# A change to a kernel

A Trainium2 kernel in Tile for eight cores. Each change is traced through the code before it is run; then its result is given, and at the end why.

## The inputs

From the reference program:

~~~python
D_MODEL = 1024
BATCH = 1
SEQ = 256
DEPTH = 2
HEAD_DIM = 64
MOBA_HEADS = 4
MOBA_BLOCK = 256
MOBA_TOPK = 3
SWA_Q_HEADS = 4
SWA_KV_HEADS = 2
SWA_WINDOW = 128
DIFF_HEADS = 4
DIFF_V_DIM = 2 * HEAD_DIM
A_Q = MOBA_HEADS * HEAD_DIM
B_Q = SWA_Q_HEADS * HEAD_DIM
B_KV = SWA_KV_HEADS * HEAD_DIM
C_QK = DIFF_HEADS * 2 * HEAD_DIM
C_V = DIFF_HEADS * DIFF_V_DIM
N_BRANCH = 3
SPLIT_SIZES = (A_Q, A_Q, A_Q, B_Q, B_KV, B_KV, C_QK, C_QK, C_V, N_BRANCH * D_MODEL)
IN_COLS = A_Q * 3 + B_Q + 2 * B_KV + 2 * C_QK + C_V + N_BRANCH * D_MODEL
D_FF = 2816
FFN_HALF = 0.5
ROPE_THETA = 10000.0
Q_BLOCK = 128
EPS = 1e-6
NEG = -1e30
kernel_name = "hybrid_moba_swa_diff_macaron"
_drawn_inputs = setup_float32
def setup_float32(seed: int = 0) -> dict:
    key = jax.random.key(0)
    ks = jax.random.split(key, 32)
    L, D, F, dh = DEPTH, D_MODEL, D_FF, HEAD_DIM
    def w(k, shape, fan_in):
        return jax.random.normal(k, shape, jnp.float32) * fan_in ** -0.5
    def gain(k, shape):
        return 1.0 + 0.02 * jax.random.normal(k, shape, jnp.float32)
    def small(k, shape, sc):
        return sc * jax.random.normal(k, shape, jnp.float32)
    return {
        "x": jax.random.normal(ks[0], (BATCH, SEQ, D), jnp.float32),
        "ffn1_norm": gain(ks[1], (L, D)),
        "ffn1_w_gate": w(ks[2], (L, D, F), D),
        "ffn1_w_up": w(ks[3], (L, D, F), D),
        "ffn1_w_down": w(ks[4], (L, F, D), F),
        "mix_norm": gain(ks[5], (L, D)),
        "w_in": w(ks[6], (L, D, IN_COLS), D),
        "moba_q_norm": gain(ks[7], (L, dh)),
        "moba_k_norm": gain(ks[8], (L, dh)),
        "swa_q_norm": gain(ks[9], (L, dh)),
        "swa_k_norm": gain(ks[10], (L, dh)),
        "swa_sinks": small(ks[11], (L, SWA_Q_HEADS), 0.5),
        "diff_q_norm": gain(ks[12], (L, dh)),
        "diff_k_norm": gain(ks[13], (L, dh)),
        "diff_lambda_q1": small(ks[14], (L, dh), 0.1),
        "diff_lambda_k1": small(ks[15], (L, dh), 0.1),
        "diff_lambda_q2": small(ks[16], (L, dh), 0.1),
        "diff_lambda_k2": small(ks[17], (L, dh), 0.1),
        "diff_subln": gain(ks[18], (L, DIFF_V_DIM)),
        "w_branch_a": w(ks[19], (L, A_Q, D), A_Q),
        "w_branch_b": w(ks[20], (L, B_Q, D), B_Q),
        "w_branch_c": w(ks[21], (L, C_V, D), C_V),
        "w_out": w(ks[22], (L, D, D), D),
        "ffn2_norm": gain(ks[23], (L, D)),
        "ffn2_w_gate": w(ks[24], (L, D, F), D),
        "ffn2_w_up": w(ks[25], (L, D, F), D),
        "ffn2_w_down": w(ks[26], (L, F, D), F),
    }
def setup_float32(seed=0):
    import zlib
    import numpy as np
    out = dict(_drawn_inputs(seed))
    spreads = {}
    factors = {'ffn1_norm': 3.959,
     'moba_q_norm': 8.0,
     'moba_k_norm': 8.0,
     'swa_q_norm': 8.0,
     'swa_k_norm': 8.0,
     'swa_sinks': 200.0,
     'diff_q_norm': 5.961,
     'diff_k_norm': 5.378,
     'diff_subln': 14.348,
     'ffn2_norm': 5.393}
    for name, (base, spread) in spreads.items():
        noise = np.random.default_rng([zlib.crc32(name.encode()), seed]).standard_normal(out[name].shape)
        drawn = base * np.exp(spread * noise) if base else spread * noise
        out[name] = __import__('jax').numpy.asarray(drawn.astype(out[name].dtype))
    for name, factor in factors.items():
        out[name] = (out[name] * factor).astype(out[name].dtype)
    return out
def setup_inputs():
    return {k: jnp.asarray(v).astype(jnp.bfloat16) for k, v in setup_float32(0).items()}
~~~

## The kernel

This version passes the check below. Parts that the changes do not touch are left out, as marked.

~~~python
import math
import numpy as np
from concourse import mybir
import concourse.bass as bass
A = mybir.ActivationFunctionType
OP = mybir.AluOpType
AX = mybir.AxisListType
F32, F16, BF, I32 = mybir.dt.float32, mybir.dt.float16, mybir.dt.bfloat16, mybir.dt.int32
G = [list(range(8))]
CORES = ("core_a", "core_b", "hbm")
MAGIC = 1597463007.0
def input_shard_spec():
# ... lines 13 to 21 left out
def _constants():
# ... lines 23 to 27 left out
    uni = np.zeros((128, 128 + 128 + 64 + 64), np.float32)
    uni[:, 0:128] = np.eye(128)
    uni[:, 128:256] = cs
    uni[:, 256:320] = np.concatenate([np.eye(64), np.eye(64)], 0)
    uni[:, 320:352], uni[:, 352:384] = -cs[:, 32:64], -cs[:, 96:128]
    per = np.zeros((8, 128, 64 + 16), np.float32)
    mask = np.zeros((8, 128, 2, 2, 256), np.float32)
    q = np.arange(128)[:, None]
    k = np.arange(256)[None]
    for c in range(8):
        swa, par = c >= 4, c % 2
        per[c, par * 64 + np.arange(64), np.arange(64)] = 1.0
        per[c, :, 64] = float(swa)
        per[c, :, 65] = float(not swa)
        per[c, 0:64, 66] = 1.0
        per[c, 64:, 67] = -1.0
        if swa:
            per[c, :, 68 + c - 4] = 1.0
        per[c, :, 72] = 0.0 if swa else -1e30
        for h in range(2):
            qa = h * 128 + q
            ok = (k <= qa) & ((qa - k < 128) if swa else True)
            mask[c, :, h, 0] = np.where(ok, 0.0, -1e30)
            qc = h * 128 + par * 64 + (q % 64)
            mask[c, :, h, 1] = np.where(k <= qc, 0.0, -1e30)
    return uni, per, mask.reshape(8, 128, 1024)
class Step:
    def __init__(self, eng, cost, deps, fn, lat, t0, bank):
        self.eng, self.cost, self.fn, self.lat, self.t0, self.bank = eng, cost, fn, lat, t0, bank
        self.deps = [d for d in deps if d is not None]
class Order:
    def __init__(self):
        self.steps = []
    def add(self, eng, cost, deps, fn, lat=0.14, t0=0.0, bank=None):
        s = Step(eng, cost, deps, fn, lat, t0, bank)
        s.n = len(self.steps)
        self.steps.append(s)
        return s
    def emit(self, plan, warm, nc_):
        if plan is None:
            import json
            print("JSON", json.dumps([[s.eng, s.cost, s.lat, s.t0, s.bank or "", [d.n for d in s.deps], s.half if hasattr(s, "half") else 0] for s in self.steps]))
            plan = [(s.n, 0, s.eng in ("EITHER", "ACT")) for s in self.steps]
        for n, fill, on_act in plan:
            s = self.steps[n]
            for i in range(fill):
                warm()
            n0 = len(nc_.cur_bb.bb.instructions)
# ... lines 76 to 82 stand in the diff
    V, S, GP, PE, SY = nc.vector, nc.scalar, nc.gpsimd, nc.tensor, nc.sync
    uni_np, per_np, mask_np = _constants()
    uni_d = nc.inline_tensor(uni_np, name="c_uni")
    per_d = nc.inline_tensor(per_np, name="c_per")
    idb_d = nc.inline_tensor(np.eye(128).astype(mybir.dt.np(BF)), name="c_idb")
    mask_d = nc.inline_tensor(mask_np.astype(mybir.dt.np(BF)), name="c_mask")
    pid = SY.partition_id()
    S.preload_act_table_set("natural_log_exp_and_others")
    x = ins["x"]
    pool = tc.sbuf_pool(name="w", bufs=1)
    w1 = tc.sbuf_pool(name="w1", bufs=1)
    psum = tc.psum_pool(name="ps", bufs=1)
    with pool as pool, w1 as w1, psum as psum:
        bank0a = psum.tile([128, 512], F32, name="bank0A")
        def bank(n):
            if n == "0A":
                return bank0a[:, 0:384]
            return psum.tile([128, 512], F32, name="bank" + n, tag="bank" + n)
        def st(shape, dt, name):
            return pool.tile(shape, dt, name=name)
        idb = st([128, 128], BF, "idb")
        uni = st([128, 384], F32, "uni")
        per = st([128, 80], F32, "per")
        xo = st([32, 1024], BF, "xo")
        grow = st([48, 128], BF, "grow")
        subl = st([128, 2], BF, "subl")
        S.dma_start(out=idb[:], in_=idb_d[:, :])
        for i, n in enumerate(["ffn1_norm", "mix_norm", "ffn2_norm"]):
            S.dma_start(out=grow[i * 16:(i + 1) * 16, :], in_=ins[n][:, :].rearrange("l (c p) -> (l c) p", p=128))
        for h in range(2):
            SY.dma_start(out=xo[h * 16:(h + 1) * 16, :], in_=x[0, bass.ds(pid * 16 + h * 128, 16), :])
        W = [dict(), dict()]
        finals = []
        issued = []
# ... lines 117 to 132 stand in the diff
                both = st([128, 8192], BF, f"wgu{f}")
                finals.append(both)
                gu = [both[:, k * 3072:(k + 1) * 3072].rearrange("p (c n) -> p c n", c=8) for k in range(2)]
            else:
                gu = [st([128, 8, 384], BF, f"w{m}{l}{f}") for m in "gu"]
            w = W[l][f] = dict(
                g=gu[0],
                u=gu[1],
                d=st([128, 3, 1024], BF, f"wd{l}{f}"),
            )
            gd = ins[f + "_w_gate"][l].rearrange("(c p) n -> p c n", p=128)
            ud = ins[f + "_w_up"][l].rearrange("(c p) n -> p c n", p=128)
            dd = ins[f + "_w_down"][l]
            GP.memset(w["g"][:, :, 352:384], 0.0)
            GP.memset(w["u"][:, :, 352:384], 0.0)
            for m, src in (("g", gd), ("u", ud)):
                for a in (0, 4):
                    wload(w[m][:, a:a + 4, 0:352], src[:, a:a + 4, :], (l, f, m), 2.82)
            for j in range(2):
                wload(w["d"][:, j, :], dd[j * 128:(j + 1) * 128, :], (l, f, "d"), 2.0)
            wload(w["d"][0:96, 2, :], dd[256:352, :], (l, f, "d"), 1.5)
        def load_mix(l):
            w = W[l]
            w["qkv"] = st([128, 8, 576], BF, f"wqkv{l}")
            w["gate"] = st([128, 8, 3, 128], BF, f"wgate{l}")
            w["bab"] = st([64, 8, 128], BF, f"wbab{l}")
            w["bc"] = st([128, 4, 128], BF, f"wbc{l}")
            w["out"] = st([128, 1024], BF, f"wo{l}")
            wi = ins["w_in"][l].rearrange("(c p) n -> p c n", p=128)
            hd = pid // 2
            swa = pid // 4
            srcs = [
                (0, 128, hd * 128 + 1280), (128, 128, hd * 128 + 1792),
                (256, 64, pid * 64 + swa * 512),
                (320, 64, pid * 64 * (1 - swa) + 256 + swa * (768 + (hd - 2) * 64)),
                (384, 64, pid * 64 * (1 - swa) + 512 + swa * (640 + (hd - 2) * 64)),
                (448, 128, hd * 128 + 2304),
            ]
            for o, n, s in srcs:
                for a in ((0, 4) if n > 64 else (0,)):
                    b = a + 4 if n > 64 else 8
                    wload(w["qkv"][:, a:b, o:o + n], wi[:, a:b, bass.ds(s, n)], (l, "mix", "qkv"), -1.0)
            for i in range(3):
                for a in (0, 4):
                    wload(w["gate"][:, a:a + 4, i, :], wi[:, a:a + 4, bass.ds(pid * 128 + 2816 + i * 1024, 128)], (l, "mix", "gate"), -1.0)
            wload(w["bab"][:, 0:4, :], ins["w_branch_a"][l].rearrange("(r p) n -> p r n", p=64), (l, "mix", "br"), -0.5)
            wload(w["bab"][:, 4:8, :], ins["w_branch_b"][l].rearrange("(r p) n -> p r n", p=64), (l, "mix", "br"), -0.5)
# ... lines 180 to 199 stand in the diff
        load_mix(1)
        load_ffn(1, "ffn2")
        ones = st([128, 128], BF, "ones")
        V.memset(ones[:], 1.0)
        c60 = st([128, 1], F32, "c60")
        V.memset(c60[:], 60.0)
        eps = st([128, 1], F32, "eps")
        V.memset(eps[:], 1e-6)
        def warm():
            PE.matmul(bank0a[:, 384:512], lhsT=ones[:], rhs=ones[:], start=True, stop=True)
        for i in range(36):
            warm()
        gps = bank("0A")
        PE.matmul(gps[:, 0:48], lhsT=grow[0:48, :], rhs=idb[0:48, 0:48], start=True, stop=True)
        gT = st([128, 50], F32, "gT")
        S.activation(out=gT[:, 0:48], in_=gps[:, 0:48], func=A.Copy)
        xT = [st([128, 8, 16], F32, f"xT{h}") for h in range(2)]
        for h in range(2):
            xps = bank("0B") if h == 0 else bank("1B")
            for c in range(8):
                PE.matmul(xps[:, c * 16:(c + 1) * 16], lhsT=xo[:, c * 128:(c + 1) * 128], rhs=idb[0:32, h * 16:h * 16 + 16], start=True, stop=True)
            V.tensor_copy(out=xT[h][:].rearrange("p c t -> p (c t)"), in_=xps[:, 0:128])
        idt = st([128, 128], F16, "id16")
        sel16 = st([128, 64], F16, "sel16")
        gsub = st([128, 2], F32, "gsub")
        CG, SG, coef, sinkc = {}, {}, {}, {}
        def small_tables():
            V.tensor_copy(out=idt[:], in_=idb[:])
            for l in range(2):
                V.tensor_scalar(out=gsub[:, l:l + 1], in0=subl[:, l:l + 1], scalar1=0.2 + 0.6 * math.exp(-0.3 * l), scalar2=None, op0=OP.mult)
            V.tensor_copy(out=sel16[:], in_=per[:, 0:64])
        def rope_tables(l):
            sflag, mflag = per[:, 64:65], per[:, 65:66]
            g6 = w1.tile([128, 6, 64], F32, name=f"g6_{l}", tag="g6")
            for d, s in ((0, 4), (2, 5)):
                GP.tensor_scalar(out=g6[:, d:d + 2], in0=gb[:, s:s + 1, l].to_broadcast([128, 2, 64]), scalar1=0.125 if d == 0 else 1.0, scalar2=None, op0=OP.mult)
            g6t = w1.tile([128, 2, 64], F32, name=f"g6t{l}", tag="g6t")
            for d, m, s in ((4, 0, 2), (5, 1, 3)):
                GP.tensor_scalar(out=g6[:, d], in0=gb[:, s, l], scalar1=sflag, scalar2=None, op0=OP.mult)
                GP.tensor_scalar(out=g6t[:, d - 4], in0=gb[:, m, l], scalar1=mflag, scalar2=None, op0=OP.mult)
            GP.tensor_tensor(out=g6[:, 4:6], in0=g6[:, 4:6], in1=g6t[:], op=OP.add)
            GP.tensor_scalar(out=g6[:, 4], in0=g6[:, 4], scalar1=0.125, scalar2=None, op0=OP.mult)
            for h in range(2):
                cg = CG[l, h] = st([128, 6, 2, 32], F16 if l else F32, f"cg{l}{h}")
                sg = SG[l, h] = st([128, 6, 2, 32], F16 if l else F32, f"sg{l}{h}")
                cos = uni[:, 128 + h * 64:128 + h * 64 + 32]
                sin = (uni[:, 320 + h * 32:352 + h * 32], uni[:, 128 + h * 64 + 32:128 + h * 64 + 64])
                g4 = g6[:].rearrange("p g (a d) -> p g a d", a=2)
# ... lines 248 to 250 left out
        def scalars(l):
# ... lines 252 to 254 left out
            for i in range(2):
                V.tensor_tensor(out=lp[:, i], in0=lb[:, 2 * i, l], in1=lb[:, 2 * i + 1, l], op=OP.mult)
            V.tensor_reduce(out=ls[:], in_=lp[:], axis=AX.X, op=OP.add)
            S.activation(out=ls[:], in_=ls[:], func=A.Exp)
            cf = st([128, 1], F32, f"cf{l}")
            V.scalar_tensor_tensor(out=cf[:], in0=ls[:, 0:1], scalar=li, in1=ls[:, 1:2], op0=OP.add, op1=OP.subtract)
            V.scalar_tensor_tensor(out=cf[:], in0=cf[:], scalar=per[:, 67:68], in1=per[:, 66:67], op0=OP.mult, op1=OP.add)
# ... lines 262 to 265 left out
            V.tensor_tensor(out=s4[:], in0=sk[:, l], in1=per[:, 68:72], op=OP.mult)
            V.tensor_reduce(out=sv[:], in_=s4[:], axis=AX.X, op=OP.add)
            V.tensor_scalar(out=sb[:], in0=sv[:], scalar1=1.0, scalar2=per[:, 72:73], op0=OP.mult, op1=OP.add)
# ... lines 269 to 274 left out
        class Half:
# ... lines 276 to 280 left out
            def add(self, eng, cost, deps, fn, lat=0.14, t0=0.0, bank=None):
                s = od.add(eng, cost, deps, fn, lat, t0, bank and f"{self.h}{bank}")
                s.half = self.h
                return s
            def bank(self, b):
                return bank(f"{self.h}{b}")
            def copy(self, n, deps, out, in_, bank, lat=0.14):
                def fn(on_act):
                    if on_act:
                        S.activation(out=out(), in_=in_(), func=A.Copy)
                    else:
                        V.tensor_copy(out=out(), in_=in_())
                return self.add("EITHER", (act(n), dve(n)), deps, fn, lat, bank=bank)
            def tile(self, shape, dt, name, tag=None):
                return w1.tile(shape, dt, name=f"{name}_{self.h}", tag=f"{tag or name}_{self.h}")
        def gather(H, *sends):
            h = H.h
            dsts = [w1.tile([t.shape[0], 8, t.shape[1]], t.dtype, name=f"ag{i}_{h}", tag=f"ag{i}_{h}") for i, t in enumerate(sends)]
            with tc.collective(replica_groups=G, shared_outs=[d[:] for d in dsts], sems=1, stream=f"s{h}") as cc:
                (recv,) = cc.sems
                inc = 0
                for d, t in zip(dsts, sends):
                    inc += cc.remote_dma_broadcast_einops(d[:], t, remote_sem=recv, repeat="R p f -> S p R f")
                cc.wait_inc(recv, inc, acquire=[d[:] for d in dsts])
            return dsts
        def alltoall(H, send, F, dt):
            dst = w1.tile([128, 8, F], dt, name=f"aa{H.h}", tag=f"aa{H.h}")
            with tc.collective(replica_groups=G, shared_outs=[dst[:]], sems=1, stream=f"s{H.h}") as cc:
                (recv,) = cc.sems
                inc = cc.remote_dma_broadcast_einops(dst[:], send, remote_sem=recv, rearrange="R p S f -> S p R f")
                cc.wait_inc(recv, inc, acquire=[dst[:]])
            return dst
        def exchange(H, size, deps, fn):
            p = H.add(PO, 0.3, deps, fn, lat=0.3)
            return H.add("DMA", size, [p], lambda: None, lat=0.45)
        def add_rsqrt(H, src, shape, scale, tag, dep, key, bank=None):
            n = int(np.prod(shape[1:]))
            def ln():
                y = H.T[key] = H.tile(shape, F32, "ry" + tag)
                S.activation(out=y[:], in_=src(), func=A.Ln, scale=scale, bias=eps[:])
            def ex():
                y = H.T[key]
                S.activation(out=y[:], in_=y[:], func=A.Exp, scale=-0.5)
            a = H.add(AC, act(n) + 0.04, [dep], ln, bank=bank)
            return a, H.add(AC, act(n), [a], ex)
        def add_norm(H, l, ni, hl, tmaj):
            h, T = H.h, H.T
            def sq():
                t = T["sq"] = H.tile([128, 8, 16], BF, "sq")
                S.activation(out=t[:], in_=xT[h][:], func=A.Square)
            def xg():
                t = T["xg"] = H.tile([128, 8, 16], F32, "xg")
                gcol = gT[:, ni * 16 + l * 8: ni * 16 + l * 8 + 8]
                V.tensor_tensor(out=t[:], in0=xT[h][:], in1=gcol.unsqueeze(2).to_broadcast([128, 8, 16]), op=OP.mult)
            def ss():
                sp = T["sp"] = H.bank("B")
                for c in range(8):
                    PE.matmul(sp[:, 0:16], lhsT=ones[:], rhs=T["sq"][:, c, :], start=(c == 0), stop=(c == 7))
            a = H.add(AC, act(128), H.x, sq, t0=5.0 + 0.7 * h)
            b = H.add(DV, dve(128), H.x, xg, t0=5.0 + 0.7 * h)
            c = H.add(PEe, 0.25, [a] + H.readers["B"], ss)
            d, e = add_rsqrt(H, lambda: T["sp"][:, 0:16], [128, 16], 1.0 / 1024, "n", c, "rn", "B")
            H.readers["B"] = [d]
            nx = 2 if hl else 1
            def scale():
                rb = T["rn"][:].unsqueeze(1).to_broadcast([128, 8, 16])
                if tmaj:
                    t = T["snd"] = H.tile([128, 16, 8, nx], F16, f"xs{nx}t", f"xs{nx}")
                    parts = [t[:, :, :, k].rearrange("p t c -> p c t") for k in range(nx)]
                else:
                    t = T["snd"] = H.tile([128, nx, 8, 16], F16, f"xs{nx}", f"xs{nx}")
                    parts = [t[:, k] for k in range(nx)]
                if not hl:
                    V.tensor_tensor(out=parts[0], in0=T["xg"][:], in1=rb, op=OP.mult)
                    return
                xn = H.tile([128, 8, 16], F32, "xn", "qsq")
                V.tensor_tensor(out=xn[:], in0=T["xg"][:], in1=rb, op=OP.mult)
                V.tensor_copy(out=parts[0], in_=xn[:])
                V.tensor_tensor(out=parts[1], in0=xn[:], in1=parts[0], op=OP.subtract)
            def send():
                t = T["snd"][:].rearrange("p a b c -> p (a b c)")
                d = gather(H, t)[0][:]
                if tmaj:
                    v = d.rearrange("p r (t c k) -> p (r t) c k", c=8, k=nx)
                    T["xs"] = [v[:, :, :, k] for k in range(nx)]
                else:
# ... lines 367 to 372 stand in the diff
            dt = F32 if hp else F16
            def down(n, b, c0, nc_):
                def f():
                    ps = T["dn", n] = H.bank(b)
                    for cc_ in range(nc_):
                        c = c0 + cc_
                        for k in range(KT):
                            PE.matmul(ps[:, cc_ * 128:(cc_ + 1) * 128], lhsT=lhs(k, c), rhs=rhs(k), start=(k == 0), stop=(k == KT - 1))
                return f
            def evac(n, c0, nc_):
                def out():
                    if "send" not in T:
                        T["send"] = w1.tile([128, 8, 8, 16], dt, name=f"send{h}", tag=f"send{h}")
                    return T["send"][:].rearrange("p r c t -> p c r t")[:, c0:c0 + nc_]
                def in_():
                    return T["dn", n][:, 0:nc_ * 128].rearrange("p (c r t) -> p c r t", c=nc_, r=8)
                return out, in_
            prev, ev = None, []
            for n, (b, c0, nc_) in enumerate((("C", 0, 3), ("D", 3, 3), ("B", 6, 2))):
                prev = H.add(PEe, 0.068 * nc_ * KT, [prev] + deps + H.readers[b], down(n, b, c0, nc_))
                e = H.copy(128 * nc_, [prev] + ev[:1], *evac(n, c0, nc_), b)
                ev.append(e)
                H.readers[b] = [e]
            def send():
                T["aa"] = alltoall(H, T.pop("send")[:].rearrange("p r c t -> p r (c t)"), 128, dt)
            x = exchange(H, 1.46 if hp else 0.73, ev, send)
            if hp:
                def red():
                    r = T["red"] = H.tile([128, 128], F32, "red", "qk")
                    V.tensor_reduce(out=r[:], in_=T["aa"][:].rearrange("p s f -> p f s"), axis=AX.X, op=OP.add)
                r = H.add(DV, dve(1024), [x], red)
            else:
                def red():
                    rp = T["red"] = H.bank("A")
                    for s in range(8):
                        PE.matmul(rp[:, 0:128], lhsT=idt[:], rhs=T["aa"][:, s, :], start=(s == 0), stop=(s == 7))
                r = H.add(PEe, 0.068 * 8, [x] + H.readers["A"], red)
            def upd():
                xf = xT[h][:].rearrange("p c t -> p (c t)")
                V.scalar_tensor_tensor(out=xf, in0=T["red"][:, 0:128], scalar=coef, in1=xf, op0=OP.mult, op1=OP.add)
            u = H.add(DV, dve(128), [r] + H.x, upd, bank=None if hp else "A")
            if not hp:
                H.readers["A"] = [u]
            H.x = [u]
        def add_sigmoid(H, z, n, tag, dep, bank, keep):
            T = H.T
            ztag = {"f0": "qt1", "f1": "qsq"}.get(tag)
            def clamp():
                T["z" + tag] = H.tile([128, n], F32, "z" + tag, ztag)
                V.tensor_scalar(out=T["z" + tag][:], in0=z(), scalar1=-60.0, scalar2=None, op0=OP.max)
            def clamp2(on_act):
# ... lines 424 to 427 left out
                S.activation(out=t[:], in_=z(), func=A.Relu, bias=c60[:])
            def e1():
                T["s" + tag] = H.tile([128, n], F32, "s" + tag, {"f0": "qt2", "f1": "sg"}.get(tag))
                S.activation(out=T["s" + tag][:], in_=T["z" + tag][:], func=A.Exp, scale=-1.0, **({"bias": c60[:]} if T.get("relu" + tag) else {}))
            def ln():
                S.activation(out=T["s" + tag][:], in_=T["s" + tag][:], func=A.Ln, bias=1.0)
            def e2():
                S.activation(out=T["s" + tag][:], in_=T["s" + tag][:], func=A.Exp, scale=-1.0)
# ... lines 436 to 490 left out
        def add_qkv(H, l, hp, kv):
# ... lines 492 to 497 left out
                def f():
                    t = T["pq", 0] = H.bank("A")
                    k_, tot = 0, 8 * nx
                    for c in range(8):
                        for k in range(nx):
                            PE.matmul(t[:, 0:256], lhsT=T["xs"][k][:, :, c], rhs=w["qkv"][:, c, 0:256], start=(k_ == 0), stop=(k_ == tot - 1))
                            k_ += 1
# ... lines 505 to 516 left out
            def sq(p, n):
                def f():
                    t = T["qsq", p] = H.tile([128, n, 64], F32, f"qsq{p}", "qsq" if p == 0 else "qsqb")
                    S.activation(out=t[:], in_=T["pq", p][:, 0:64 * n].rearrange("p (g d) -> p g d", g=n), func=A.Square)
                return f
            def ssum(p, n):
                def f():
                    t = T["qss", p] = H.tile([128, n], F32, f"qss{p}")
                    V.tensor_reduce(out=t[:], in_=T["qsq", p][:], axis=AX.X, op=OP.add)
                return f
            def t1(p, n):
                def f():
                    if p == 0 or ("qt1" not in T) or T["qt1l"] != l:
                        T["qt1"], T["qt1l"] = H.tile([128, 6, 2, 32], d2, f"qt1{l}", "qt1"), l
                        T["qt2"] = H.tile([128, 6, 2, 32], d2, f"qt2{l}", "qt2")
                    q6 = T["pq", p][:, 0:64 * n].rearrange("p (g a d) -> p g a d", g=n, a=2)
                    V.tensor_tensor(out=T["qt1"][:, 4 * p:4 * p + n], in0=q6, in1=CG[l, h][:, 4 * p:4 * p + n], op=OP.mult)
                return f
            def t2(p, n, a):
                def f():
                    q6 = T["pq", p][:, 0:64 * n].rearrange("p (g a d) -> p g a d", g=n, a=2)
                    V.tensor_tensor(out=T["qt2"][:, 4 * p:4 * p + n, a], in0=q6[:, :, 1 - a], in1=SG[l, h][:, 4 * p:4 * p + n, a], op=OP.mult)
                return f
            def radd(p, n):
                def f():
                    sl = slice(4 * p, 4 * p + n)
                    V.tensor_tensor(out=T["qt1"][:, sl], in0=T["qt1"][:, sl], in1=T["qt2"][:, sl], op=OP.add)
                return f
            def qscale(p, n):
                def f():
                    t = T["qk", p] = H.tile([128, 64 * n], F16, f"qk{p}", "qk" if p == 0 else "qkb")
                    V.tensor_tensor(out=t[:].rearrange("p (g d) -> p g d", g=n), in0=T["qt1"][:, 4 * p:4 * p + n].rearrange("p g a d -> p g (a d)"),
                                    in1=T["rq%d" % p][:].unsqueeze(2).to_broadcast([128, n, 64]), op=OP.mult)
                return f
            def trans(p):
                def f():
                    qk = T["qk", p]
                    if p == 1:
                        t = T["pt", 1] = H.bank("B")
                        PE.matmul(t[0:64, 0:128], lhsT=qk[:, 0:64], rhs=idt[:], start=True, stop=True)
                        PE.matmul(t[0:64, 128:256], lhsT=qk[:, 64:128], rhs=idt[:], start=True, stop=True)
                    else:
                        t = T["pt", 0] = H.bank("D")
                        PE.matmul(t[:, 0:64], lhsT=qk[:, 0:128], rhs=sel16[:], start=True, stop=True)
                        PE.matmul(t[:, 64:192], lhsT=qk[:, 128:256], rhs=idt[:], start=True, stop=True)
# ... lines 562 to 574 left out
            R = H.readers
            gemm = [H.add(PEe, 0.132 * 8 * nx, [x] + pieces[l, "mix", "qkv"] + R["A"], pqk(0))]
            gemm.append(H.add(PEe, 0.165 * 8 + (0.066 * 8 if hp else 0), [x, gemm[0]] + pieces[l, "mix", "qkv"] + R["B"], pqk1))
# ... lines 578 to 581 left out
            for p, n in ((0, 4), (1, 2)):
# ... lines 583 to 585 left out
                if p == 1:
                    vc = H.copy(192, [a], lambda: kv["v"][h][:], lambda: T["pq", 1][:, 128:320], "B")
                    rd.append(vc)
# ... lines 589 to 597 left out
                scales.append(qs)
                sums.append(s1)
# ... lines 600 to 605 left out
            q1, q0 = qs_
# ... lines 607 to 609 left out
            return q0, q1, gs
        def add_attn(H, l, hp, kv, q0, q1):
# ... lines 612 to 616 left out
            def s_ab():
                t = T["sab"] = H.bank("A")
                PE.matmul(t[:, 0:K], lhsT=T["qT", 1][:], rhs=kab[:, 0:K], start=True, stop=False)
                PE.matmul(t[:, 0:K], lhsT=idb[:], rhs=maskb[:, h, 0, 0:K], start=False, stop=True)
                PE.matmul(t[:, K:K + 1], lhsT=idb[:], rhs=sinkc[l][:], start=True, stop=True)
            def s_d():
# ... lines 623 to 626 left out
                PE.matmul(t[:, 0:K], lhsT=idb[:], rhs=maskb[:, h, 1, 0:K], start=False, stop=True, skip_group_check=True)
            def smax(i):
                def f():
                    t = T["st", i] = H.tile([128, 4], F32, f"st{i}")
                    V.tensor_reduce(out=t[:, 1:2], in_=T[("sab", "sd")[i]][:, 0:K + 1 - i], axis=AX.X, op=OP.max, negate=True)
                return f
            def sexp(i):
                def f():
                    t = T["st", i]
                    p = T["P", i] = H.tile([128, 257 - i], F16, f"P{i}", f"qt{i + 1}")
                    S.activation(out=p[:, 0:K + 1 - i], in_=T[("sab", "sd")[i]][:, 0:K + 1 - i], func=A.Exp, bias=t[:, 1:2], accum_out=t[:, 2:3])
                return f
            def srec(i):
                def f():
                    t = T["st", i]
                    V.reciprocal(out=t[:, 3:4], in_=t[:, 2:3])
                return f
            def diag(i):
                def f(on_act):
                    d = T["D", i] = H.tile([128, 64 if i else 128], F16, f"D{i}")
                    if i:
                        V.tensor_scalar(out=d[:], in0=uni[:, 256:320], scalar1=T["st", i][:, 3:4], scalar2=coef[l][:], op0=OP.mult, op1=OP.mult)
                    elif on_act:
                        S.activation(out=d[:], in_=uni[:, 0:128], func=A.Copy, scale=T["st", i][:, 3:4])
                    else:
                        V.tensor_scalar(out=d[:], in0=uni[:, 0:128], scalar1=T["st", i][:, 3:4], scalar2=None, op0=OP.mult)
# ... lines 653 to 655 left out
                def f():
                    t = T["pa", i] = H.bank("CD"[1 - i])
                    for kt in range(h + 1):
                        PE.matmul(t[:, kt * w:kt * w + w], lhsT=T["P", i][:, kt * 128:kt * 128 + 128], rhs=T["D", i][:], start=True, stop=True)
# ... lines 660 to 667 left out
                def f():
                    t = T["po", i] = H.bank("AB"[i])
                    for kt in range(h + 1):
                        if i:
                            PE.matmul(t[:, 0:64], lhsT=vs[kt][:, 64:192], rhs=T["aT", 1][:, kt * 64:kt * 64 + 64], start=(kt == 0), stop=(kt == h))
                        else:
                            PE.matmul(t[0:64, 0:128], lhsT=vs[kt][:, 0:64], rhs=T["aT", 0][:, kt * 128:kt * 128 + 128], start=(kt == 0), stop=(kt == h))
                return f
            sab = H.add(PEe, (0.05 + 0.00045 * K) * (f32 + 1), [q0] + [k["kab"] for k in ks] + R["A"] + [kv["scal"]], s_ab)
            sd = H.add(PEe, (0.05 + 0.00045 * K) * (2 * f32 + 1), [q1] + [k["kc"] for k in ks] + R["B"], s_d)
            av_ = []
            mm = T["mm"]
            for i, s, b in ((0, sab, "D"), (1, sd, "C")):
# ... lines 681 to 689 left out
                av_.append(H.add(PEe, 0.08 * (h + 1), [cp] + [k["v"] for k in ks] + R["AB"[i]], av(i)))
# ... lines 691 to 693 left out
            def osq():
                t = T["osq"] = H.tile([128, 64], BF, "osq")
                S.activation(out=t[:], in_=T["po", 1][:, 0:64], func=A.Square)
# ... lines 697 to 710 left out
            def send():
                T["od"] = gather(H, T["oc"][:], T["oab"][:])
            return exchange(H, 0.73, [o1, o6, mm["gate"]], send)
        def add_merge(H, l, ag, gs):
            T, R = H.T, H.readers
            w = W[l]
            def py():
                oc, oab = T["od"]
# ... lines 719 to 721 left out
                        PE.matmul(t[:, i * 128:(i + 1) * 128], lhsT=w["bab"][:, i * 4 + r, :], rhs=oab[:, i * 4 + r, :], start=(r == 0), stop=(r == 3))
                for r in range(4):
                    PE.matmul(t[:, 256:384].rearrange("p (a t) -> p a t", a=2), lhsT=w["bc"][:, r, :], rhs=oc[:, 2 * r:2 * r + 2, :], start=(r == 0), stop=(r == 3))
            def mul():
                t = T["gm"] = H.tile([128, 384], F16, "gm", "zg")
                V.tensor_tensor(out=t[:], in0=T["sg"][:], in1=T["py"][:, 0:384], op=OP.mult)
            def add1():
                t = T["gm"]
                V.tensor_tensor(out=t[:, 0:128], in0=t[:, 0:128], in1=t[:, 128:256], op=OP.add)
            def add2():
                t = T["gm"]
                m = T["mg"] = H.tile([128, 128], F16, "mg")
                V.tensor_tensor(out=m[:], in0=t[:, 0:128], in1=t[:, 256:384], op=OP.add)
            p = H.add(PEe, 0.068 * 12, [ag] + pieces[l, "mix", "br"] + R["A"], py)
            a = H.add(DV, dve(384), [p, gs], mul, bank="A")
            R["A"] = [a]
            b = H.add(DV, 0.14, [a], add1)
            c = H.add(DV, 0.14, [b], add2)
            add_residual(H, lambda k, c: w["out"][:, c * 128:(c + 1) * 128], lambda k: T["mg"][:], 1, 1.0, False, [c] + pieces[l, "mix", "out"])
        def add_out(H):
            T, h, R = H.T, H.h, H.readers
            def ob():
                t = T["ob"] = H.tile([128, 8, 16], BF, "ob")
                V.tensor_copy(out=t[:], in_=xT[h][:])
            def tr(i):
                def f():
                    t = T["pf", i] = H.bank("CD"[i])
                    for c in range(4):
                        PE.matmul(t[0:16, c * 128:(c + 1) * 128], lhsT=T["ob"][:, i * 4 + c, :], rhs=idb[:], start=True, stop=True)
                return f
            def ev(i):
                def out_():
                    if "of" not in T:
                        T["of"] = w1.tile([16, 1024], BF, name=f"of{h}", tag=f"send{h}")
                    return T["of"][:, i * 512:(i + 1) * 512]
                return out_, lambda: T["pf", i][0:16, :]
            def send():
                fin = finals[h][0:16, :].rearrange("p (r f) -> p r f", r=8)
                with tc.collective(replica_groups=G, shared_outs=[fin], sems=1, stream=f"s{h}") as cc:
                    (recv,) = cc.sems
                    inc = cc.remote_dma_broadcast_einops(fin, T["of"][:], remote_sem=recv, repeat="R p f -> S p R f")
                    cc.wait_inc(recv, inc, acquire=[fin])
                SY.dma_start(out=out[0, h * 128:(h + 1) * 128, :].rearrange("(r t) f -> t r f", t=16), in_=fin)
            a = H.add(DV, dve(128), H.x, ob)
            t0 = H.add(PEe, 0.27, [a] + R["C"], tr(0))
            t1 = H.add(PEe, 0.27, [a, t0] + R["D"], tr(1))
            e0 = H.copy(512, [t0], *ev(0), "C")
            e1 = H.copy(512, [t1], *ev(1), "D")
# ... lines 770 to 775 stand in the diff
            a = H0.add("GP", 9.0 if l == 0 else 7.0, [d or smalls], (lambda l: lambda: rope_tables(l))(l))
            b = H0.add(DV, 1.6, [smalls], (lambda l: lambda: (small_tables() if l == 0 else None, scalars(l)))(l), lat=0.5)
            d = a
            tb.append((a, b))
        for l in range(2):
# ... lines 781 to 786 stand in the diff
                q0, q1, gs = add_qkv(H, l, False, kv)
                ag = add_attn(H, l, hp, kv, q0, q1)
                add_merge(H, l, ag, gs)
            for H in halves:
                add_ffn(H, l, "ffn2", False, False)
        for H in halves:
            add_out(H)
        E_ = mybir.EngineType
        with tc.manual_schedule(engines={E_.PE, E_.Activation, E_.DVE}):
            od.emit(PLAN, warm, nc)
~~~

## The check

Each version is built for the chip and then run in the instruction-level simulator with its race detector on. The run must end, and the outputs must be finite and agree with the reference within bounds. A version can fail by a data race, a semaphore race, a deadlock, NaN or inf, wrong values, a read of memory that it has not written, or a refusal by the build. The simulator fills memory that was never written with NaN and refuses most reads of bytes that still belong to an earlier tile. Tile gives a tile its slot at its first write; tiles of one tag take their slots in the order in which the code first writes them, while other ready work may be reordered; a deadlock over slots is found when the kernel is built.

## Change 1, to the kernel above

~~~diff
--- before.py
+++ after.py
@@ -76,7 +76,7 @@
             s.fn(on_act) if s.eng == "EITHER" else s.fn()
             li = [i.name for i in nc_.cur_bb.bb.instructions[n0:]]
             print("STEP", n, 0, s.eng, getattr(s, "half", 0), s.fn.__qualname__.split(".")[-1] if s.fn.__name__ != "f" else s.fn.__qualname__.split(".")[-3], li[0] if li else "-", li[-1] if li else "-")
-PLAN = None
+PLAN = [[72,0,1],[71,0,1],[73,0,1],[108,0,0],[107,0,1],[74,0,0],[109,1,1],[75,0,0],[110,0,0],[76,0,1],[111,0,1],[112,0,1],[77,0,0],[78,0,1],[143,0,0],[113,0,0],[114,0,1],[79,27,1],[80,0,0],[115,0,1],[85,0,0],[86,0,0],[87,0,0],[81,0,1],[88,0,1],[116,0,1],[89,0,0],[90,0,1],[91,0,0],[82,0,0],[92,0,1],[121,0,1],[122,0,1],[123,0,0],[117,0,0],[124,0,1],[83,0,0],[125,0,0],[126,0,0],[127,0,0],[118,0,0],[128,0,0],[93,0,0],[95,0,0],[84,0,0],[68,0,1],[67,0,0],[119,0,1],[94,0,1],[70,0,1],[120,0,0],[96,0,1],[130,0,1],[97,1,1],[129,0,1],[132,0,0],[131,0,1],[98,0,1],[99,0,0],[133,0,1],[100,0,0],[101,0,0],[134,0,0],[135,0,0],[102,0,0],[103,0,1],[137,0,1],[136,0,0],[138,0,0],[104,0,1],[139,0,0],[69,0,0],[105,0,0],[140,0,1],[106,0,0],[145,0,1],[144,0,1],[146,35,0],[141,0,0],[147,0,0],[148,0,1],[149,0,0],[142,0,0],[150,0,1],[223,0,1],[222,0,1],[151,0,0],[224,15,0],[225,0,1],[226,0,1],[227,0,0],[152,4,0],[228,0,0],[154,0,0],[155,0,1],[159,0,1],[229,0,0],[156,0,1],[160,0,0],[161,0,0],[157,0,0],[153,0,0],[158,0,0],[180,0,1],[162,0,1],[181,0,0],[163,0,0],[182,0,1],[164,0,0],[169,0,0],[230,0,1],[168,0,0],[183,0,1],[170,0,1],[166,0,0],[167,0,0],[165,0,0],[232,0,0],[172,0,1],[233,0,0],[171,0,0],[173,0,1],[175,0,0],[234,0,0],[174,0,1],[176,0,1],[235,0,0],[237,0,0],[177,0,1],[236,0,1],[258,0,1],[231,0,1],[178,0,0],[240,0,0],[238,0,0],[179,0,0],[259,0,0],[239,0,0],[260,0,0],[241,0,0],[185,0,1],[245,0,1],[184,0,1],[261,0,0],[193,0,1],[242,0,1],[250,0,1],[194,0,0],[186,0,1],[246,0,0],[244,0,1],[187,0,0],[195,0,1],[247,0,1],[251,0,0],[196,0,1],[188,0,0],[252,0,1],[248,0,0],[197,9,1],[243,0,0],[189,0,1],[249,0,1],[198,0,1],[190,0,0],[253,0,0],[199,0,1],[191,0,0],[201,0,0],[254,0,0],[192,0,1],[202,0,0],[255,0,1],[200,0,1],[203,0,1],[257,0,0],[256,0,0],[204,0,0],[263,3,1],[205,0,1],[206,0,1],[262,0,1],[271,0,1],[207,0,1],[264,0,0],[272,0,1],[265,0,0],[273,0,0],[274,0,1],[208,8,0],[266,0,0],[267,0,0],[268,0,0],[209,0,0],[275,0,1],[269,0,1],[276,0,0],[270,1,1],[210,0,0],[277,0,0],[278,0,1],[211,0,0],[279,0,1],[212,0,1],[280,0,0],[214,0,0],[213,0,1],[216,0,1],[281,0,0],[215,0,1],[217,0,0],[282,0,1],[218,0,1],[283,0,1],[219,0,1],[284,0,0],[220,19,0],[285,0,0],[221,0,1],[301,0,0],[300,0,0],[302,4,0],[286,0,1],[303,0,1],[304,0,1],[305,0,0],[287,0,0],[306,0,1],[288,0,0],[307,0,0],[289,0,1],[290,9,1],[292,0,0],[291,0,1],[308,0,0],[293,0,0],[294,0,1],[309,0,0],[295,0,1],[296,0,1],[314,0,0],[310,0,1],[297,0,0],[315,0,0],[318,0,1],[311,0,1],[316,0,0],[319,0,1],[312,0,0],[317,0,0],[320,0,0],[298,0,1],[322,0,0],[321,0,1],[313,0,1],[324,0,0],[299,0,0],[323,0,0],[336,0,1],[337,0,0],[338,2,1],[325,0,0],[326,0,1],[339,0,0],[340,0,0],[341,0,1],[327,0,1],[328,0,0],[342,0,1],[343,0,0],[330,0,0],[329,0,1],[331,0,0],[332,0,1],[344,3,0],[345,0,0],[333,0,1],[350,0,1],[346,0,1],[351,0,0],[354,0,0],[347,0,0],[352,0,0],[355,0,0],[334,0,1],[353,0,0],[356,0,0],[348,0,0],[335,0,0],[357,0,1],[373,0,0],[372,0,1],[358,0,0],[349,0,1],[360,0,0],[374,0,0],[359,0,1],[375,0,1],[361,0,1],[376,0,0],[377,0,1],[362,3,0],[378,0,0],[363,0,1],[364,0,1],[379,0,1],[366,0,0],[365,0,1],[367,0,1],[368,0,1],[380,3,1],[369,0,0],[381,0,0],[386,0,1],[382,0,1],[387,0,1],[370,0,1],[390,0,0],[388,0,1],[383,0,1],[391,0,0],[371,0,0],[389,0,0],[409,0,0],[392,0,0],[384,0,0],[408,0,0],[393,0,0],[410,0,1],[394,0,1],[385,0,0],[411,0,1],[396,0,0],[412,0,0],[413,0,1],[395,0,1],[414,0,0],[397,0,0],[415,0,0],[398,6,0],[399,0,0],[400,0,0],[416,0,1],[401,0,0],[402,0,1],[417,0,0],[403,0,1],[404,0,0],[422,0,1],[418,0,0],[405,0,0],[423,0,0],[426,0,0],[419,0,1],[424,0,1],[427,0,0],[420,0,0],[425,0,1],[428,0,0],[406,0,1],[430,0,0],[429,0,0],[421,0,0],[432,0,1],[407,0,0],[431,0,0],[444,0,1],[445,0,1],[446,2,0],[433,0,0],[434,0,0],[447,0,0],[448,0,1],[449,0,1],[436,0,0],[435,0,0],[450,0,0],[451,0,0],[438,0,0],[437,0,1],[439,0,1],[440,0,1],[454,2,0],[441,0,0],[442,0,0],[480,0,1],[452,0,0],[443,0,0],[481,0,1],[523,0,1],[522,0,0],[482,0,1],[524,0,1],[456,0,1],[453,0,1],[483,0,0],[457,0,1],[525,0,1],[458,0,0],[526,0,0],[527,0,1],[455,0,0],[462,0,0],[528,0,0],[467,0,0],[459,0,1],[468,0,1],[529,0,1],[472,0,0],[460,0,1],[469,0,1],[473,0,0],[461,0,0],[470,0,0],[474,0,0],[463,0,1],[471,0,1],[530,11,0],[475,0,1],[476,0,1],[477,0,0],[534,0,0],[531,0,1],[479,0,0],[533,0,0],[478,0,0],[537,0,1],[535,0,0],[484,0,0],[538,0,1],[547,0,1],[464,0,0],[536,0,0],[532,0,1],[539,0,1],[545,0,0],[486,0,0],[466,0,1],[540,0,1],[465,0,1],[548,0,0],[487,0,0],[550,0,1],[549,0,0],[541,0,1],[551,0,0],[546,0,1],[488,0,1],[552,0,0],[553,0,0],[489,0,1],[542,0,0],[554,0,0],[485,0,0],[558,0,1],[543,0,0],[490,0,1],[555,0,0],[544,0,1],[493,0,1],[491,0,1],[556,0,0],[494,0,0],[557,0,0],[492,1,0],[559,0,1],[563,0,0],[495,0,1],[496,0,0],[500,0,1],[562,0,1],[560,0,0],[571,0,1],[497,0,1],[564,0,1],[498,0,1],[572,0,0],[499,1,0],[501,0,0],[573,0,0],[565,0,1],[502,1,0],[574,0,0],[503,0,1],[566,0,0],[575,0,1],[561,0,0],[576,0,0],[504,0,1],[567,0,1],[577,1,0],[505,0,0],[568,0,1],[579,0,1],[506,0,1],[569,0,0],[580,0,1],[507,0,0],[581,0,0],[570,0,1],[582,0,0],[578,0,1],[583,0,0],[584,0,0],[508,4,1],[585,0,0],[509,0,1],[586,2,1],[510,0,0],[511,0,1],[512,0,0],[587,0,1],[514,0,1],[513,0,1],[516,0,0],[588,0,1],[515,0,1],[517,0,0],[589,0,1],[518,0,0],[590,4,1],[519,0,1],[592,0,0],[591,0,1],[594,0,0],[593,0,1],[595,0,0],[596,0,0],[520,3,0],[597,0,1],[521,0,0],[601,0,1],[600,0,1],[602,4,1],[598,0,1],[603,0,1],[604,0,1],[605,0,1],[599,0,0],[606,0,1],[637,0,0],[636,0,0],[607,0,0],[638,6,1],[639,0,0],[640,0,0],[641,0,1],[608,4,0],[642,0,1],[643,0,0],[609,0,0],[614,0,0],[610,0,0],[615,0,0],[644,0,0],[618,0,0],[616,0,1],[611,0,0],[619,0,0],[617,0,1],[645,0,1],[620,0,1],[621,0,1],[612,0,1],[650,0,0],[646,0,0],[651,0,0],[622,0,1],[652,0,1],[613,0,0],[624,0,1],[654,0,0],[653,0,1],[647,0,1],[623,0,1],[655,0,1],[625,0,1],[656,0,1],[648,0,1],[657,0,0],[626,0,1],[658,0,0],[660,0,1],[649,0,0],[627,0,1],[628,0,0],[659,0,1],[661,0,0],[630,0,0],[629,0,1],[662,0,1],[631,0,1],[632,0,0],[663,0,1],[664,0,0],[633,0,0],[666,0,1],[665,0,0],[667,0,0],[634,0,1],[668,0,1],[635,0,0],[669,0,0],[672,0,0],[673,4,0],[674,0,0],[675,0,0],[670,0,1],[676,0,1],[671,0,0],[677,0,0],[679,0,0],[678,0,0],[680,4,0],[681,0,1],[682,0,0],[683,0,1],[684,0,1],[685,0,1]]
 def kernel(tc, ins, outs):
     nc = tc.nc
     out = outs[0]
@@ -117,16 +117,24 @@
         FLY = 3
         od = Order()
         pieces = {}
+        EARLY, later, held = 4, [], []
         def wload(out, in_, key, kb, fly=FLY):
             n = len(issued)
-            d = (S if n < 2 else SY).dma_start(out=out, in_=in_)
-            if n >= fly:
-                tc.add_manual_dep(d.ins, issued[-fly][0].ins.name,
-                                  mybir.DependencyInfo(mybir.DependencyClass.Sync, mybir.DependencyReason.DATA),
-                                  reason="weight loads in flight")
+            def go():
+                d = (S if n < 2 else SY).dma_start(out=out, in_=in_)
+                if n >= fly:
+                    tc.add_manual_dep(d.ins, issued[n - fly][0].ins.name,
+                                      mybir.DependencyInfo(mybir.DependencyClass.Sync, mybir.DependencyReason.DATA),
+                                      reason="weight loads in flight")
+                issued[n][0] = d
             s = od.add("DMA", kb * 0.388 if kb > 0 else -kb * 0.728, [issued[-fly][1]] if n >= fly else [], lambda: None,
-                       lat=1.6, t0=0.9 + 0.4 * n if n < 2 else 3.0 + 0.4 * n)
-            issued.append((d, s))
+                       lat=1.6, t0=1.7 + 0.4 * n if n < 4 else 0.0)
+            issued.append([None, s])
+            if n < EARLY:
+                go()
+            else:
+                later.append(go)
+                held.append(s)
             pieces.setdefault(key, []).append(s)
         def load_ffn(l, f):
             if l == 0:
@@ -180,20 +188,23 @@
             wload(w["bc"][:], ins["w_branch_c"][l].rearrange("(r p) n -> p r n", p=128), (l, "mix", "br"), -1.0)
             wload(w["out"][:], ins["w_out"][l], (l, "mix", "out"), 2.0)
         load_ffn(0, "ffn1")
-        SY.dma_start(out=subl[:], in_=ins["diff_subln"][:, :].rearrange("l p -> p l"))
-        smalls = od.add("DMA", 4.0, [issued[-2][1]], lambda: None, lat=1.6)
-        SY.dma_start(out=uni[:], in_=uni_d[:, :])
-        SY.dma_start(out=per[:], in_=per_d[bass.ds(pid, 1), :, :].rearrange("o p f -> (o p) f"))
+        smalls = od.add("DMA", 4.5, [issued[-1][1]], lambda: None, lat=1.6)
+        held.append(smalls)
         gb = st([128, 6, 2, 64], BF, "gb")
-        for i, n in enumerate(["moba_q_norm", "moba_k_norm", "swa_q_norm", "swa_k_norm", "diff_q_norm", "diff_k_norm"]):
-            SY.dma_start(out=gb[:, i], in_=ins[n][:, :].partition_broadcast(128))
         lb = st([128, 4, 2, 64], BF, "lb")
-        for i, n in enumerate(["q1", "k1", "q2", "k2"]):
-            SY.dma_start(out=lb[:, i], in_=ins["diff_lambda_" + n][:, :].partition_broadcast(128))
         sk = st([128, 2, 4], BF, "sk")
-        SY.dma_start(out=sk[:], in_=ins["swa_sinks"][:, :].partition_broadcast(128))
         maskb = st([128, 2, 2, 256], BF, "maskb")
-        SY.dma_start(out=maskb[:].rearrange("p h m k -> p (h m k)"), in_=mask_d[bass.ds(pid, 1), :, :].rearrange("o p f -> (o p) f"))
+        def small_loads():
+            SY.dma_start(out=subl[:], in_=ins["diff_subln"][:, :].rearrange("l p -> p l"))
+            SY.dma_start(out=uni[:], in_=uni_d[:, :])
+            SY.dma_start(out=per[:], in_=per_d[bass.ds(pid, 1), :, :].rearrange("o p f -> (o p) f"))
+            for i, n in enumerate(["moba_q_norm", "moba_k_norm", "swa_q_norm", "swa_k_norm", "diff_q_norm", "diff_k_norm"]):
+                SY.dma_start(out=gb[:, i], in_=ins[n][:, :].partition_broadcast(128))
+            for i, n in enumerate(["q1", "k1", "q2", "k2"]):
+                SY.dma_start(out=lb[:, i], in_=ins["diff_lambda_" + n][:, :].partition_broadcast(128))
+            SY.dma_start(out=sk[:], in_=ins["swa_sinks"][:, :].partition_broadcast(128))
+            SY.dma_start(out=maskb[:].rearrange("p h m k -> p (h m k)"), in_=mask_d[bass.ds(pid, 1), :, :].rearrange("o p f -> (o p) f"))
+        later.append(small_loads)
         load_mix(0)
         load_ffn(0, "ffn2")
         load_ffn(1, "ffn1")
@@ -367,6 +378,7 @@
                     v = d.rearrange("p r (k c t) -> p k r c t", c=8, k=nx)
                     T["xs"] = [v[:, k] for k in range(nx)]
             f = H.add(DV, dve(128) * (3 if hl else 1), [b, e], scale)
+            T.setdefault("rel", f)
             return exchange(H, 0.73 * nx, [f], send)
         def add_residual(H, lhs, rhs, KT, coef, hp, deps):
             h, T = H.h, H.T
@@ -770,6 +782,7 @@
             exchange(H, 0.73, [e0, e1], send)
         halves = [Half(h) for h in range(2)]
         H0 = halves[0]
+        held_ = list(held)
         tb = []
         d = None
         for l in range(2):
@@ -781,6 +794,10 @@
             hp = l == 0
             for H in halves:
                 add_ffn(H, l, "ffn1", hp, hp)
+            if l == 0:
+                rel = od.add("SP", 0.01, [halves[1].T["rel"]], lambda: [f() for f in later], lat=0.5)
+                for st_ in held_:
+                    st_.deps.append(rel)
             kv = dict(kc=st([128, 256], F16, f"kc{l}"), kab=st([64, 256], F16, f"kab{l}"),
                       v=[st([128, 192], F16, f"v{l}{h}") for h in range(2)], steps=[None, None], tables=tb[l][0], scal=tb[l][1])
             for H in halves:
~~~

### Trace

1. The diff, hunk by hunk.
 - `PLAN` becomes an explicit list of `[step, warm fills, on_act]`. It sets the order in which PE, ACT and DVE work is written, and the number of `warm()` matmuls into `bank0a[:, 384:512]`.
 - `wload` wraps its DMA and manual dependency in `go()`. Pieces 0..3 run at once; the rest go to `later`, and their model steps to `held`.
 - The small loads (`subl`, `uni`, `per`, `gb`, `lb`, `sk`, `maskb`) move into `small_loads`, appended to `later`. Their tiles are still created at the same place.
 - `add_norm` records `T.setdefault("rel", f)`.
 - `held_` copies `held`. After the `l == 0` ffn1 steps a new "SP" step `rel` runs `[f() for f in later]`, and the held steps get it as a dependency.

2. Does the plan index the new step list correctly? One `load_ffn` makes 4 + 2 + 1 = 7 pieces, and four of them make 28. One `load_mix` makes 9 (qkv) + 6 (gate) + 2 + 1 + 1 = 19, and two make 38. With `smalls`, 28 + 38 + 1 = 67, so steps 0..66 are DMA models whose function is `lambda: None`, and leaving them out of the plan costs nothing. The table steps are 67..70. The plan's openings 71/72 and 107/108 put 36 steps in each ffn half: 71..106 and 107..142. So `rel` is 143, and `[143,0,0]` is in the plan. The mix halves are 144..221 and 222..299, ffn2 300..371, ffn1 of layer 1 372..443, mix 444..599, ffn2 600..671, and `add_out` 672..685 (two of 7). The plan ends at 685. The numbering agrees.

3. Do the deferred loads come before their readers? In `add_norm` the steps are sq, xg, ss, ln, ex, scale, send, DMA, so `scale` of half 1 is 112. The plan reads `[112,0,1],[77,0,0],[78,0,1],[143,0,0],[113,0,0]`, so 143 follows its dependency. The first readers are the gate/up matmuls, 79 with 27 fills, after 143. Those weights are pieces 0..3 in any case: `g` for a = 0, 4 and `u` for a = 0, 4, exactly `EARLY = 4`. Pieces 4..6 are `d`, read from 97 on. The small tables run at 68 and 67, long after 143. `idt`, written in `small_tables`, is first needed by the transposes and the non-hp residual, both from 152 on. Before 143 only `ones`, `idb`, `grow`, `xo`, `gT`, `eps` and `xT` are used, and none of them moved. All writes precede the reads in traced order, so Tile sees each as an ordinary read after write.

4. Does `go` bind the right values? `n`, `fly`, `out` and `in_` are locals of each `wload` call, so the closures do not share a loop variable. `src`, `a` and `o` are evaluated when the argument is built. For n = 3, `issued[0][0]` is set; `issued.append([None, s])` precedes `go()`, so `issued[n][0] = d` has a place. For n = 4 the predecessor is `issued[1][0]`, set early. For n = 7, `issued[4][0]` is set because `later` runs in order and `small_loads` only sits between pieces 6 and 7. For the last piece, n = 65, `issued[62][0]` is set. No `None.ins` occurs, and the chain points only backward, so it forms no cycle. `issued[-fly]` before the append is the same entry as `issued[n - fly]`.

5. Could the SP loads now hang behind the exchanges? The emitted loads carry no real wait on step 112: `held` dependencies feed only the printed cost model, and `emit` never reads `deps`. The DMAs read `ins` and constants and write fresh tiles. The pool is `bufs=1` with a distinct name per tile, so no slot must be released first. `manual_schedule` names PE, Activation and DVE; SP stays with the scheduler. Nothing in an SP load waits on a collective, and the only other SP instructions are the early `xo` loads and the final `out` store.

6. `pid` expressions: `per_d[bass.ds(pid, 1)...]` is now built later, still on `SY`, the engine that owns `pid`. `per` and `maskb` keep the same ranges. `finals` are the layer 0 `wgu` tiles. Their pads are memset by `GP` up front, disjoint from the columns 0:352 loaded later, and they are overwritten at the end only after the ffn reads, which stand ahead of `add_out` in the plan.

7. The new order itself is the wider risk: can a tag be rewritten ahead of an old reader? `P0` and `P1` take tags `qt1` and `qt2`. Layer 0, half 0: the qkv steps 152..183 all appear before 185 (`s_d`), 184 (`s_ab`), 193/194 and 186/187. Half 1 likewise has 230..261 before 263 and 262.

8. Layer 1 interleaves more tightly: 484 (`s_ab`) and 486 precede 464, 466 and 465. If the 25 steps 455..479 divide as twelve for p = 0 and thirteen for p = 1 with the v copy, then 463 is `qscale(0)` and 464..466 its transpose and copies. The lines that fix this are left out. 463 and 476 (`qscale(1)`) stand before 487 (`sexp(0)`), so the last read of `qt1` comes before `P0` takes the slot, and 464..466 touch `qk`, bank D and copies only. For half 1, 541 and 554 precede 565. `s_ab` needs nothing of 464..466: its query and keys come from the p = 1 chain (`[q0]`, from `q1, q0 = qs_`), so its early place is consistent.

9. Do residual banks hold? 97, 98, 99, 100, 101, 102 come in order. For half 1, 137 (bank B) precedes 136 (copy from D), different banks. `send` is made by the first evacuation and popped at 103 or 139, after all three.

10. Do extra fills harm an accumulation in bank 0A? `warm` has `start=True`, and the Trainium skill's PSUM page says such a matmul clears the written-bits of the whole bank on the quadrants it touches. A group in 0A must therefore not be open across a fill. Fills come only between steps, and each printed group (`pqk`, `s_ab`, `py`, `red`, `av`) starts and stops within one step function. The ffn gate/up lines are left out; in the first ffn the fill stands before 79, ahead of the group. Data in columns 0:384 is untouched by a clear of bits, and evacuation reads against `warm` writes are tracked on one tile, `bank0a`.

11. `T["rel"]` collides with no key: the sigmoid key is `"relu" + tag`. `st_` does not shadow `st`. `emit` calls `s.fn()` for engine "SP", and its `__name__` is `<lambda>`, so the qualname split is safe.

12. Weighing: no fault is found. The riskiest new access is the read of `d`, `uni`, `per` and `gb` after their moved loads; it is closed by `[143,0,0]` standing ahead of 79, 68 and 67. The residual risk is a tag or bank order in the plan that rests on the left-out qkv and ffn lines. The forecast is a pass.

Verdict before the run: it passes the check (chance of passing: 87 in 100).

### Result

The version passed the check.

## Why change 1 passed

A near version read memory that it had not written, or went out of bounds:

~~~text
concourse.bass_interp.WorkerFailure: Worker process crashed during simulation: 1 (exit code 1), 2 (exit code 1), 3 (exit code 1), 4 (exit code 1), 5 (exit code 1), 6 (exit code 1), 7 (exit code 1), 8 (exit code 1)
Worker 1 raised RuntimeError: Attempt to read data for sbuf tensor subl_112 (id: 11) accessed memory that's uninitialized
(The other workers' errors are in this exception's `raised`, and on stderr.)
~~~

From that version to this one:

~~~diff
--- before.py
+++ after.py
@@ -77,5 +77,5 @@
             li = [i.name for i in nc_.cur_bb.bb.instructions[n0:]]
             print("STEP", n, 0, s.eng, getattr(s, "half", 0), s.fn.__qualname__.split(".")[-1] if s.fn.__name__ != "f" else s.fn.__qualname__.split(".")[-3], li[0] if li else "-", li[-1] if li else "-")
-PLAN = None
+PLAN = [[72,0,1],[71,0,1],[73,0,1],[108,0,0],[107,0,1],[74,0,0],[109,1,1],[75,0,0],[110,0,0],[76,0,1],[111,0,1],[112,0,1],[77,0,0],[78,0,1],[143,0,0],[113,0,0],[114,0,1],[79,27,1],[80,0,0],[115,0,1],[85,0,0],[86,0,0],[87,0,0],[81,0,1],[88,0,1],[116,0,1],[89,0,0],[90,0,1],[91,0,0],[82,0,0],[92,0,1],[121,0,1],[122,0,1],[123,0,0],[117,0,0],[124,0,1],[83,0,0],[125,0,0],[126,0,0],[127,0,0],[118,0,0],[128,0,0],[93,0,0],[95,0,0],[84,0,0],[68,0,1],[67,0,0],[119,0,1],[94,0,1],[70,0,1],[120,0,0],[96,0,1],[130,0,1],[97,1,1],[129,0,1],[132,0,0],[131,0,1],[98,0,1],[99,0,0],[133,0,1],[100,0,0],[101,0,0],[134,0,0],[135,0,0],[102,0,0],[103,0,1],[137,0,1],[136,0,0],[138,0,0],[104,0,1],[139,0,0],[69,0,0],[105,0,0],[140,0,1],[106,0,0],[145,0,1],[144,0,1],[146,35,0],[141,0,0],[147,0,0],[148,0,1],[149,0,0],[142,0,0],[150,0,1],[223,0,1],[222,0,1],[151,0,0],[224,15,0],[225,0,1],[226,0,1],[227,0,0],[152,4,0],[228,0,0],[154,0,0],[155,0,1],[159,0,1],[229,0,0],[156,0,1],[160,0,0],[161,0,0],[157,0,0],[153,0,0],[158,0,0],[180,0,1],[162,0,1],[181,0,0],[163,0,0],[182,0,1],[164,0,0],[169,0,0],[230,0,1],[168,0,0],[183,0,1],[170,0,1],[166,0,0],[167,0,0],[165,0,0],[232,0,0],[172,0,1],[233,0,0],[171,0,0],[173,0,1],[175,0,0],[234,0,0],[174,0,1],[176,0,1],[235,0,0],[237,0,0],[177,0,1],[236,0,1],[258,0,1],[231,0,1],[178,0,0],[240,0,0],[238,0,0],[179,0,0],[259,0,0],[239,0,0],[260,0,0],[241,0,0],[185,0,1],[245,0,1],[184,0,1],[261,0,0],[193,0,1],[242,0,1],[250,0,1],[194,0,0],[186,0,1],[246,0,0],[244,0,1],[187,0,0],[195,0,1],[247,0,1],[251,0,0],[196,0,1],[188,0,0],[252,0,1],[248,0,0],[197,9,1],[243,0,0],[189,0,1],[249,0,1],[198,0,1],[190,0,0],[253,0,0],[199,0,1],[191,0,0],[201,0,0],[254,0,0],[192,0,1],[202,0,0],[255,0,1],[200,0,1],[203,0,1],[257,0,0],[256,0,0],[204,0,0],[263,3,1],[205,0,1],[206,0,1],[262,0,1],[271,0,1],[207,0,1],[264,0,0],[272,0,1],[265,0,0],[273,0,0],[274,0,1],[208,8,0],[266,0,0],[267,0,0],[268,0,0],[209,0,0],[275,0,1],[269,0,1],[276,0,0],[270,1,1],[210,0,0],[277,0,0],[278,0,1],[211,0,0],[279,0,1],[212,0,1],[280,0,0],[214,0,0],[213,0,1],[216,0,1],[281,0,0],[215,0,1],[217,0,0],[282,0,1],[218,0,1],[283,0,1],[219,0,1],[284,0,0],[220,19,0],[285,0,0],[221,0,1],[301,0,0],[300,0,0],[302,4,0],[286,0,1],[303,0,1],[304,0,1],[305,0,0],[287,0,0],[306,0,1],[288,0,0],[307,0,0],[289,0,1],[290,9,1],[292,0,0],[291,0,1],[308,0,0],[293,0,0],[294,0,1],[309,0,0],[295,0,1],[296,0,1],[314,0,0],[310,0,1],[297,0,0],[315,0,0],[318,0,1],[311,0,1],[316,0,0],[319,0,1],[312,0,0],[317,0,0],[320,0,0],[298,0,1],[322,0,0],[321,0,1],[313,0,1],[324,0,0],[299,0,0],[323,0,0],[336,0,1],[337,0,0],[338,2,1],[325,0,0],[326,0,1],[339,0,0],[340,0,0],[341,0,1],[327,0,1],[328,0,0],[342,0,1],[343,0,0],[330,0,0],[329,0,1],[331,0,0],[332,0,1],[344,3,0],[345,0,0],[333,0,1],[350,0,1],[346,0,1],[351,0,0],[354,0,0],[347,0,0],[352,0,0],[355,0,0],[334,0,1],[353,0,0],[356,0,0],[348,0,0],[335,0,0],[357,0,1],[373,0,0],[372,0,1],[358,0,0],[349,0,1],[360,0,0],[374,0,0],[359,0,1],[375,0,1],[361,0,1],[376,0,0],[377,0,1],[362,3,0],[378,0,0],[363,0,1],[364,0,1],[379,0,1],[366,0,0],[365,0,1],[367,0,1],[368,0,1],[380,3,1],[369,0,0],[381,0,0],[386,0,1],[382,0,1],[387,0,1],[370,0,1],[390,0,0],[388,0,1],[383,0,1],[391,0,0],[371,0,0],[389,0,0],[409,0,0],[392,0,0],[384,0,0],[408,0,0],[393,0,0],[410,0,1],[394,0,1],[385,0,0],[411,0,1],[396,0,0],[412,0,0],[413,0,1],[395,0,1],[414,0,0],[397,0,0],[415,0,0],[398,6,0],[399,0,0],[400,0,0],[416,0,1],[401,0,0],[402,0,1],[417,0,0],[403,0,1],[404,0,0],[422,0,1],[418,0,0],[405,0,0],[423,0,0],[426,0,0],[419,0,1],[424,0,1],[427,0,0],[420,0,0],[425,0,1],[428,0,0],[406,0,1],[430,0,0],[429,0,0],[421,0,0],[432,0,1],[407,0,0],[431,0,0],[444,0,1],[445,0,1],[446,2,0],[433,0,0],[434,0,0],[447,0,0],[448,0,1],[449,0,1],[436,0,0],[435,0,0],[450,0,0],[451,0,0],[438,0,0],[437,0,1],[439,0,1],[440,0,1],[454,2,0],[441,0,0],[442,0,0],[480,0,1],[452,0,0],[443,0,0],[481,0,1],[523,0,1],[522,0,0],[482,0,1],[524,0,1],[456,0,1],[453,0,1],[483,0,0],[457,0,1],[525,0,1],[458,0,0],[526,0,0],[527,0,1],[455,0,0],[462,0,0],[528,0,0],[467,0,0],[459,0,1],[468,0,1],[529,0,1],[472,0,0],[460,0,1],[469,0,1],[473,0,0],[461,0,0],[470,0,0],[474,0,0],[463,0,1],[471,0,1],[530,11,0],[475,0,1],[476,0,1],[477,0,0],[534,0,0],[531,0,1],[479,0,0],[533,0,0],[478,0,0],[537,0,1],[535,0,0],[484,0,0],[538,0,1],[547,0,1],[464,0,0],[536,0,0],[532,0,1],[539,0,1],[545,0,0],[486,0,0],[466,0,1],[540,0,1],[465,0,1],[548,0,0],[487,0,0],[550,0,1],[549,0,0],[541,0,1],[551,0,0],[546,0,1],[488,0,1],[552,0,0],[553,0,0],[489,0,1],[542,0,0],[554,0,0],[485,0,0],[558,0,1],[543,0,0],[490,0,1],[555,0,0],[544,0,1],[493,0,1],[491,0,1],[556,0,0],[494,0,0],[557,0,0],[492,1,0],[559,0,1],[563,0,0],[495,0,1],[496,0,0],[500,0,1],[562,0,1],[560,0,0],[571,0,1],[497,0,1],[564,0,1],[498,0,1],[572,0,0],[499,1,0],[501,0,0],[573,0,0],[565,0,1],[502,1,0],[574,0,0],[503,0,1],[566,0,0],[575,0,1],[561,0,0],[576,0,0],[504,0,1],[567,0,1],[577,1,0],[505,0,0],[568,0,1],[579,0,1],[506,0,1],[569,0,0],[580,0,1],[507,0,0],[581,0,0],[570,0,1],[582,0,0],[578,0,1],[583,0,0],[584,0,0],[508,4,1],[585,0,0],[509,0,1],[586,2,1],[510,0,0],[511,0,1],[512,0,0],[587,0,1],[514,0,1],[513,0,1],[516,0,0],[588,0,1],[515,0,1],[517,0,0],[589,0,1],[518,0,0],[590,4,1],[519,0,1],[592,0,0],[591,0,1],[594,0,0],[593,0,1],[595,0,0],[596,0,0],[520,3,0],[597,0,1],[521,0,0],[601,0,1],[600,0,1],[602,4,1],[598,0,1],[603,0,1],[604,0,1],[605,0,1],[599,0,0],[606,0,1],[637,0,0],[636,0,0],[607,0,0],[638,6,1],[639,0,0],[640,0,0],[641,0,1],[608,4,0],[642,0,1],[643,0,0],[609,0,0],[614,0,0],[610,0,0],[615,0,0],[644,0,0],[618,0,0],[616,0,1],[611,0,0],[619,0,0],[617,0,1],[645,0,1],[620,0,1],[621,0,1],[612,0,1],[650,0,0],[646,0,0],[651,0,0],[622,0,1],[652,0,1],[613,0,0],[624,0,1],[654,0,0],[653,0,1],[647,0,1],[623,0,1],[655,0,1],[625,0,1],[656,0,1],[648,0,1],[657,0,0],[626,0,1],[658,0,0],[660,0,1],[649,0,0],[627,0,1],[628,0,0],[659,0,1],[661,0,0],[630,0,0],[629,0,1],[662,0,1],[631,0,1],[632,0,0],[663,0,1],[664,0,0],[633,0,0],[666,0,1],[665,0,0],[667,0,0],[634,0,1],[668,0,1],[635,0,0],[669,0,0],[672,0,0],[673,4,0],[674,0,0],[675,0,0],[670,0,1],[676,0,1],[671,0,0],[677,0,0],[679,0,0],[678,0,0],[680,4,0],[681,0,1],[682,0,0],[683,0,1],[684,0,1],[685,0,1]]
 def kernel(tc, ins, outs):
     nc = tc.nc
~~~

It could most easily have broken at the moved small loads. `small_loads` now writes `subl`, `uni`, `per`, `gb`, `lb`, `sk` and `maskb` only when step 143 runs `lambda: [f() for f in later]`. The dependencies on `rel` and `smalls` order nothing in the program: `emit` writes the steps in the order of `plan`. So the plan must put 143 ahead of the readers, and the new `PLAN` does: `[143,0,0]` is its fifteenth entry, and 68, 67, 70 and 69 come after it. Tile then sees each load as a write before the read.

The near version differs only in `PLAN = None`. `emit` then takes `for s in self.steps`, in creation order, where 67 to 70 come before 143. Step 68 runs `small_tables`, whose `V.tensor_scalar(out=gsub[...], in0=subl[...])` reads `subl` before any DMA to it has been written in the program. The message names `subl_112` as uninitialized; it does not name the reading instruction, but this line is the only read of `subl` in the printed code. `rope_tables`, step 67, reads `gb` equally early.

The kernel before the change also had `PLAN = None`, but there `SY.dma_start(out=subl[:], ...)` stood in the kernel body, ahead of `od.emit`. The deciding rule, that a tile must be written before it is read in traced order, comes from the code and the message. The near version on a chip: not run.

The trace in hindsight. The forecast was right. Step 3 decided it, by placing 143 ahead of 68 and 67.

Step 5: "`emit` never reads `deps`". Its `plan is None` branch prints `[d.n for d in s.deps]`; what holds is that deps never order the emission. Step 5: "the only other SP instructions are the early `xo` loads and the final `out` store". `pid = SY.partition_id()` is another.

Step 8: "484 (`s_ab`) and 486 precede 464, 466 and 465". The plan has 484, 464, 486, 466, 465, so 486 follows 464.

Step 10: "in the first ffn the fill stands before 79". Among the steps of that ffn, 71 to 142, the plan also has one fill before 109 and one before 97.

Steps 3 (what 79 reads), 8 (the split of 455..479) and 10 (the ffn groups) rested on left-out lines. The pass settles their order doubts in the simulator only.

To carry over. When loads move from the kernel body into a step that a plan emits, find that step's place in the order actually emitted, with and without the plan, and compare it with each tile's first reader; model dependencies do not order the program here.
